# A change to a kernel

A Trainium2 kernel in raw Bass. Each change is traced through the code before it is run; then its result is given, and at the end why.

## The inputs

From the reference program:

~~~python
D_MODEL = 1024
BATCH = 1
SEQ = 512
DEPTH = 1
MIX_WIDTH = D_MODEL
SGU_WIDTH = MIX_WIDTH // 2
SGU_HEADS = 4
SGU_HEAD_DIM = SGU_WIDTH // SGU_HEADS
SGU_CHUNK = 128
RET_WIDTH = MIX_WIDTH - SGU_WIDTH
RET_HEADS = 4
RET_HEAD_DIM = RET_WIDTH // RET_HEADS
RET_CHUNK = 128
ROPE_BASE = 10000.0
IN_WIDTH = 2 * SGU_WIDTH + 4 * RET_WIDTH
IN_SPLITS = (SGU_WIDTH, 2 * SGU_WIDTH, 2 * SGU_WIDTH + RET_WIDTH,
             2 * SGU_WIDTH + 2 * RET_WIDTH, 2 * SGU_WIDTH + 3 * RET_WIDTH)
PEER_HEADS = 8
PEER_N_KEYS = 128
PEER_N_EXPERTS = PEER_N_KEYS * PEER_N_KEYS
PEER_TOPK = 16
PEER_QUERY_DIM = 256
PEER_KEY_DIM = PEER_QUERY_DIM // 2
PEER_TOKEN_BLOCK = 128
LN_EPS = 1e-5
GN_EPS = 1e-5
DEEPNORM_ALPHA = (2.0 * DEPTH) ** 0.25
DEEPNORM_BETA = (8.0 * DEPTH) ** -0.25
kernel_name = "hybrid_sgu_retention_peer_deepnorm"
_drawn_inputs = setup_inputs
def setup_inputs(seed: int = 0) -> dict:
    key = jax.random.key(seed)
    ks = jax.random.split(key, 20)
    f32 = jnp.float32
    nrm = lambda k, shape, scale: jax.random.normal(k, shape, f32) * scale
    base_decay = jnp.asarray(np.log(2.0 ** (5.0 + np.arange(RET_HEADS)) - 1.0), f32)
    return {
        "x": jax.random.normal(ks[0], (BATCH, SEQ, D_MODEL), f32),
        "w_in": nrm(ks[1], (DEPTH, D_MODEL, IN_WIDTH), D_MODEL ** -0.5),
        "sgu_ln_w": 1.0 + nrm(ks[2], (DEPTH, SGU_WIDTH), 0.02),
        "sgu_ln_b": nrm(ks[3], (DEPTH, SGU_WIDTH), 0.02),
        "sgu_w_s": nrm(ks[4], (DEPTH, SGU_HEADS, SGU_CHUNK, SGU_CHUNK), SGU_CHUNK ** -0.5),
        "sgu_b": 1.0 + nrm(ks[5], (DEPTH, SGU_HEADS, SGU_CHUNK), 0.02),
        "ret_decay_fwd": base_decay[None] + nrm(ks[6], (DEPTH, RET_HEADS), 0.05),
        "ret_decay_bwd": base_decay[None] + nrm(ks[7], (DEPTH, RET_HEADS), 0.05),
        "ret_gn_w": 1.0 + nrm(ks[8], (DEPTH, RET_WIDTH), 0.02),
        "w_out": nrm(ks[9], (DEPTH, MIX_WIDTH, D_MODEL), DEEPNORM_BETA * MIX_WIDTH ** -0.5),
        "ln1_w": 1.0 + nrm(ks[10], (DEPTH, D_MODEL), 0.02),
        "ln1_b": nrm(ks[11], (DEPTH, D_MODEL), 0.02),
        "peer_w_q": nrm(ks[12], (DEPTH, D_MODEL, PEER_HEADS * PEER_QUERY_DIM), D_MODEL ** -0.5),
        "peer_sub_keys": nrm(ks[13], (DEPTH, PEER_HEADS, 2, PEER_N_KEYS, PEER_KEY_DIM), PEER_KEY_DIM ** -0.5),
        "peer_u": nrm(ks[14], (DEPTH, PEER_N_EXPERTS, D_MODEL), D_MODEL ** -0.5),
        "peer_v": nrm(ks[15], (DEPTH, PEER_N_EXPERTS, D_MODEL), DEEPNORM_BETA),
        "ln2_w": 1.0 + nrm(ks[16], (DEPTH, D_MODEL), 0.02),
        "ln2_b": nrm(ks[17], (DEPTH, D_MODEL), 0.02),
    }
def setup_inputs(seed=0):
    import zlib
    import numpy as np
    out = dict(_drawn_inputs(seed))
    spreads = {}
    factors = {'sgu_ln_w': 3.209,
     'sgu_ln_b': 3.275,
     'sgu_b': 3.139,
     'ret_gn_w': 3.358,
     'ln2_w': 2.855,
     'ln2_b': 2.874}
    for name, (base, spread) in spreads.items():
        noise = np.random.default_rng([zlib.crc32(name.encode()), seed]).standard_normal(out[name].shape)
        drawn = base * np.exp(spread * noise) if base else spread * noise
        out[name] = __import__('jax').numpy.asarray(drawn.astype(out[name].dtype))
    for name, factor in factors.items():
        out[name] = (out[name] * factor).astype(out[name].dtype)
    return out
~~~

## The kernel

This version passes the check below. Parts that the changes do not touch are left out, as marked.

~~~python
import numpy as np
import concourse.bass as bass
from concourse import mybir
from contextlib import ExitStack
P = 128
SEQ, D = 512, 1024
NT = SEQ // P
KC = D // P
GW = 512
HEADS = 4
PH, TOPK, NK = 8, 16, 128
RING = 6
TILE0 = 4
ZSTAT_ROW = 272
GATHERED = 2
GUNITS = GATHERED * PH
DENSE = (NT - GATHERED) * P
HALF = NK // 2
DPAIRS = 4
FILL = list(range(16, HALF)) + list(range(16))
ROWS = GUNITS * TOPK
GROUPS = DENSE // 8
LAG = 2 * TOPK
EARLY = 6
EARLY_STEP = 16 * EARLY // GROUPS
LATE = HALF // 2 - EARLY
ROUND_ROW = 80
FIRST_ROWS = 3
QUARTER = HALF // 2
TEAMS = DENSE // 16
SPREAD = ((1, 0), (1, 1))
def team_rows(r, s):
    first = {(0, 1): ROUND_ROW + 1, (1, 0): ROUND_ROW + 31, (1, 1): ROUND_ROW + 61}[r, s]
    return [first + m * 15 // 8 for m in range(TEAMS)]
def teams_after(n):
    return [(r, s, m) for r, s in SPREAD for m, row in enumerate(team_rows(r, s)) if row == n]
def products_after(n):
    return [k for k in range(HALF // 2) if n == team_rows(1, 1)[0] + (k + 2) * 15 // 8]
def sequence(r, n):
    if n < HALF:
        return n if r == 0 else HALF + n - 2 * LATE if n >= 2 * LATE else 2 * HALF + 2 * EARLY + n
    return 2 * HALF * r + n + (2 * EARLY if r == 0 else 0)
SEQUENCE = sorted((sequence(r, n), r, n) for r in range(2) for n in range(0, 2 * HALF, 2))
def chosen_before(n):
    units = []
    if n % TOPK == 2 and n // TOPK + 2 < GUNITS:
        units.append(n // TOPK + 2)
    if n >= 8 and (n - 8) % 3 == 0 and (n - 8) // 3 < DENSE // P * PH:
        units.append(GUNITS + (n - 8) // 3)
    return units
BATCH = 4
WIDE = 4
PAIRS = WIDE * TOPK + (TOPK - WIDE) * WIDE
HEAD_ORDER = list(range(TILE0, PH)) + list(range(TILE0))
ALPHA = 2.0 ** 0.25
EPS = 1e-5
SCALE = float(P) ** -0.5
STRIP = 2 * SEQ - P
NEG = -3.0e38
PIECES = 2
GATE_SCALE = 2.0 ** 14
GV, GU, GQ, GK, GRV, GG = range(6)
GROUP_COL = {GV: 512, GU: 0, GQ: 1024, GK: 1536, GRV: 2048, GG: 2560}
WRING = 4
WPART = 4
def static_jobs():
    jobs = []
    def add(kind, *arg, by):
        jobs.append((kind, arg, by))
    def split(g, *parts):
        for c in parts:
            jobs.append(("split", (g, c), None))
    def transposed(t):
        add("xT", t, 0, by="dve")
        add("xT", t, 1, by="dve")
    transposed(0)
    split(GV, 0)
    transposed(1)
    split(GV, 1, 2, 3)
    for t in range(NT):
        add("gv", t, by="act")
        if t + 2 < NT:
            transposed(t + 2)
        if t in (1, 2):
            split(GU, 2 * (t - 1), 2 * (t - 1) + 1)
    add("wsT", by="act")
    for q in range(4):
        add("keysT", q, by="dve")
    for c in range(4):
        add("gu", c, by="act")
        if c < 2:
            split(GQ, 2 * c, 2 * c + 1)
    for h in range(HEADS):
        add("mix", h, by="dve")
    for i in range(2 * NT):
        w, t = divmod(i, NT)
        add("qk", w, t, by="dve")
        if i:
            add("qkT", *divmod(i - 1, NT), by="act")
        if t in (1, 2):
            split(GK + w, 2 * t - 2, 2 * t - 1)
    for t in range(NT):
        add("rv", t, by="act")
        if t == 0:
            add("qkT", 1, NT - 1, by="act")
        if t < 2:
            split(GG, 2 * t, 2 * t + 1)
    def score(h):
        for m in range(NT):
            add("score", h, m, by="dve")
    score(0)
    add("rg", 0, by="act")
    score(1)
    add("rg", 1, by="act")
    add("read", 0, by="dve")
    add("rg", 2, by="act")
    add("rg", 3, by="act")
    score(2)
    add("read", 1, by="dve")
    score(3)
    jobs.append(("norm", (1,), None))
    add("read", 2, by="dve")
    add("read", 3, by="dve")
    jobs.append(("norm", (3,), None))
    add("outA", 0, 0, by="dve")
    add("outA", 0, 1, by="dve")
    for h in range(HEADS):
        add("rT", h, by="act")
    front = len(jobs)
    for kind, *arg in (("out", 0, 0), ("out", 0, 1), ("outA", 1, 0), ("hT", 0, 0), ("hT", 0, 1),
                       ("query0", 0), ("keys0", 0), ("query0", 1), ("keys0", 1), ("outA", 1, 1),
                       ("out", 1, 0), ("out", 1, 1), ("out", 2, 0), ("out", 2, 1), ("query0", 2), ("keys0", 2),
                       ("out", 3, 0), ("out", 3, 1), ("query0", 3), ("keys0", 3),
                       ("hT", 1, 0), ("hT", 1, 1), ("hT", 2, 0), ("hT", 2, 1), ("hT", 3, 0), ("hT", 3, 1)):
        add(kind, *arg, by="dve" if kind in ("out", "outA") else "act")
    for t in range(GATHERED):
        jobs.append(("scale", (t,), None))
    for n in range(PH):
        add("query", n, 0, by="act")
        if n:
            add("keys", n - 1, 0, by="act")
        add("query", n, 1, by="act")
        if n:
            add("keys", n - 1, 1, by="act")
    add("keys", PH - 1, 0, by="act")
    add("keys", PH - 1, 1, by="act")
    during = {(0, 2): 0, (0, 9): 1, (0, 20): 2, (0, 28): 3, (1, 5): 8, (1, 12): 9, (1, 21): 10}
    def dense_first_half(r):
        for n in range(LATE if r == 1 else HALF // 2):
            if r == 1 and n < TEAMS:
                add("team", 1, 1, n, by="act")
                if n + 1 < TEAMS:
                    jobs.append(("onehot", (1, n + 1), None))
            add("act", r, n, by="act" if r == 0 else "dve")
            if (r, n) in during:
                jobs.append(("gelu", (during[r, n],), None))
            if (r, n) == (0, 24):
                jobs.append(("gates", (), None))
            if (r, n) == (0, 29):
                add("selT", 0, by="act")
                add("selT", 1, by="act")
    def gate_round():
        waiting = []
        for n in range(GROUPS):
            jobs.append(("half", (n,), None))
            while waiting and waiting[0] <= EARLY_STEP * (n - 1):
                add("act", 1, LATE + waiting.pop(0) // 16 - 1, by="dve")
            add("gate", n, by="dve")
            jobs.append(("early", (n,), None))
            if EARLY_STEP * (n + 1) // 16 > EARLY_STEP * n // 16:
                waiting.append(EARLY_STEP * (n + 1) // 16 * 16)
        for done in waiting:
            add("act", 1, LATE + done // 16 - 1, by="dve")
    def dense_second_half(r, units):
        for u in units:
            jobs.append(("gelu", (u,), None))
        if r == 0:
            jobs.append(("onehot", (0, 0), None))
        for n in range(HALF):
            if r == 0 and n >= QUARTER + 1 and (n - QUARTER) % 2:
                m = (n - QUARTER) // 2
                add("team", 1, 0, m, by="act")
                jobs.append(("onehot", divmod(m + 1, TEAMS), None))
                if m in between:
                    jobs.append(("gelu", (between[m],), None))
            jobs.append(("expert", (r, n), None))
    between = {1: 6, 9: 7}
    dense_first_half(0)
    gate_round()
    dense_second_half(0, range(4, 6))
    dense_first_half(1)
    dense_second_half(1, range(11, GUNITS))
    placed, used, n_front, n_score, n_late = [], [0] * 8, 0, 0, 0
    scoring = late = False
    for i, (kind, arg, by) in enumerate(jobs):
        if kind in ("split", "norm", "scale", "gelu", "gates", "expert", "onehot", "half", "early"):
            placed.append((kind, arg, by, None, None))
            continue
        if kind == "out" and arg[0] < 2:
            b, n = next((b, n) for k, a, _, b, n in placed if k == "outA" and a == arg)
            placed.append((kind, arg, by, b, n))
            continue
        scoring = scoring or kind == "score"
        b = n_front % 8
        n_front += 1
        late = late or kind == "outA"
        if kind == "outA":
            b = 2 * arg[0] + arg[1]
        elif kind == "read":
            b = 4 + arg[0]
        elif kind == "gate":
            b = 4 + arg[0] % 2
        elif kind == "act" and arg[0] == 1 and arg[1] >= LATE:
            b = 6 + arg[1] % 2
        elif scoring and not late:
            b = n_score % 4
            n_score += 1
        elif late:
            b = 4 + n_late % 4
            n_late += 1
        placed.append((kind, arg, by, b, used[b]))
        used[b] += 1
    return placed, used, front
def layer(nc, x, w_in, sgu_ln_w, sgu_ln_b, sgu_w_s, sgu_b, decay_fwd, decay_bwd, gn_w, w_out, ln1_w, ln1_b,
          w_q, sub_keys, peer_u, peer_v, ln2_w, ln2_b, rope, u_pairs, v_pairs, out):
    f32, i32 = mybir.dt.float32, mybir.dt.int32
    u32 = mybir.dt.uint32
    f32r = mybir.dt.float32r
    bf16 = mybir.dt.bfloat16
    f16 = mybir.dt.float16
    ALU, ACT = mybir.AluOpType, mybir.ActivationFunctionType
    AX = mybir.AxisListType
    JOBS, USED, FRONT = static_jobs()
    BANK = {(kind,) + arg: (b, n) for kind, arg, _, b, n in JOBS}
    TEAM = [("team",) + rs + (m,) for rs in SPREAD for m in range(TEAMS)]
    TEAM0 = {rs: k * TEAMS for k, rs in enumerate(SPREAD)}
    ctx = ExitStack()
    with ctx:
        def sb(name, shape, dt=f32):
            return ctx.enter_context(nc.sbuf_tensor(name, shape, dt))
        def sem(name):
            return ctx.enter_context(nc.semaphore(name))
        def parts(name, shape):
            with nc.sbuf_tensor(name, shape, f32r) as view:
                return view
        wparts = parts("weight_parts", [P, WRING * KC * GW])[:, :].rearrange("p (s k n) -> p s k n", s=WRING, k=KC)
        big = sb("big", [P, 16 * D])
        wring = big[:, :].rearrange("p (s k n) -> p s k n", s=WRING, k=KC)
        rows = big[:, :].rearrange("p (s n) -> p s n", n=D)
        urow = [rows[:, s, :] for s in range(RING)]
        vrow = [rows[:, 8 + s, :] for s in range(RING)]
        xlo = parts("x_lo", [P, NT * D])[:, :].rearrange("p (t k n) -> p t k n", t=NT, k=KC)
        xh = sb("xh", [P, NT * D])
        spare_acts = sb("spare_acts", [P, 1024])
        xhi = parts("x_hi", [P, KC * SEQ])[:, :].rearrange("p (k n) -> p k n", k=KC)
        xT = sb("xT", [P, KC, SEQ])
        def w_lo(g):
            return wparts[:, 2 * (g % 2), :, :]
        def w_hi(g):
            return wparts[:, 2 * (g % 2) + 1, :, :]
        def w_full(g):
            return wring[:, 2 * (g % 2), :, :]
        prob1 = big[:, 0:2048].rearrange("p (m n) -> p m n", m=NT)
        rnorm = big[:, 2048:4096].rearrange("p (h n) -> p h n", h=HEADS)
        y = sb("y", [P, NT * D])
        strip = y[:, 0:HEADS * STRIP].rearrange("p (h n) -> p h n", h=HEADS)
        pool_mem = sb("pool_mem", [P, 20480])
        S = pool_mem[:, 0:8192]
        mix1 = pool_mem[:, 8192:12288]
        qk1 = pool_mem[:, 12288:16384]
        lnp = pool_mem[:, 16384:18432].rearrange("p (a n) -> p a n", a=2)
        keysT = pool_mem[:, 18432:20480].rearrange("p (q n) -> p q n", q=2 * PH)
        X = pool_mem[:, 4096:20480].rearrange("p (i n) -> p i n", i=HALF)
        lnp2 = S[:, 0:2048].rearrange("p (a n) -> p a n", a=2)
        S4 = S.rearrange("p (t q n) -> p t q n", t=NT, q=2 * PH)
        rv = S[:, 0:2048].rearrange("p (t n) -> p t n", t=NT)
        gate = S[:, 2048:4096].rearrange("p (t n) -> p t n", t=NT)
        keys_raw = S[:, 2048:4096].rearrange("p (q n) -> p q n", q=2 * PH)
        gains = S[:, 4096:6144].rearrange("p (g n) -> p g n", g=4)
        prob0 = S[:, 6144:8192].rearrange("p (m n) -> p m n", m=NT)
        ws_raw = S[:, 6144:6656].rearrange("p (h n) -> p h n", h=HEADS)
        tmp = S[:, 6144:8192].rearrange("p (m n) -> p m n", m=NT)
        prob = [prob0, prob1]
        mixT = mix1.rearrange("p (k n) -> p k n", k=KC)
        vln = mixT[:, 4:8, :]
        ahead, behind = (mix1[:, 2048 + 1024 * i:2048 + 1024 * i + STRIP] for i in range(2))
        acc_rows = [y[:, t * D:(t + 1) * D] for t in range(GATHERED)]
        qh0 = y[:, 2 * D:2 * D + 512].rearrange("p (s q n) -> p s q n", s=2, q=2)
        qh = mix1[:, D:3 * D].rearrange("p (s q n) -> p s q n", s=2, q=2)
        qkT = qk1.rearrange("p (a h n) -> p a h n", a=2, h=HEADS)
        wq = qk1.rearrange("p (s k n) -> p s k n", s=2, k=KC)
        wr = sb("wr", [P, 1024])
        wsT = wr[:, 0:512].rearrange("p (h n) -> p h n", h=HEADS)
        ropet = wr[:, 512:1024].rearrange("p (t a n) -> p t a n", t=NT, a=2)
        xT1 = xT[:, :, :].rearrange("p k n -> p (k n)")
        hT = xT1.rearrange("p (a k n) -> p a k n", a=2, k=KC)
        dring = [y[:, 2048:4096], big[:, 6 * D:8 * D], big[:, 14 * D:16 * D], xT1[:, 0:2048]]
        ohj = wr[:, :].bitcast(f16).rearrange("p (b q n t) -> p b q n t", b=2, q=2, t=4)
        lookd = wr[:, :].bitcast(bf16)
        ohi = sb("ohi", [P, 2, 2, PIECES, HALF, 4], f16)
        grid = sb("grid", [P, NK, 4], f16)
        table = sb("table", [P, TOPK, TOPK], bf16)
        work = sb("work", [P, 512])
        lookg = work[:, 0:256].bitcast(bf16)
        ohi16 = ohi[:].rearrange("p b q c n t -> p b (q c n t)").rearrange(
            "p b (q c n t) -> p b q c n t", q=4, c=PIECES, t=4)
        alpha_ident = ohi[:].rearrange("p b q c n t -> p (b q c n t)")[:, 0:2 * P].bitcast(f32)
        eq16 = work[:, 0:256].bitcast(f16).rearrange("p (q n t) -> p q n t", q=4, t=4)
        eqi = [work[:, 256 * k:256 * k + 256].bitcast(f16).rearrange("p (q n t) -> p q n t", q=2, t=4)
               for k in range(2)]
        ident = sb("ident", [P, P])
        zstat = sb("zstat", [P, 5, 2])
        zsum, zmean, zvar, zscale, zshift = (zstat[:, k, :] for k in range(5))
        zsq = [pool_mem[:, 4096 + a * D:4096 + (a + 1) * D] for a in range(2)]
        iota = sb("iota", [P, NK])
        dec = sb("dec", [P, 10, 2 * HEADS])
        st = sb("st", [P, 8, 6])
        mv = sb("mv", [P, 8, 2])
        nw = sb("nw", [P, 4, 8])
        top = sb("top", [P, 2, TOPK])
        topi = sb("topi", [P, BATCH + 1, 2, TOPK], u32)
        pos = sb("pos", [P, BATCH + 1, TOPK], u32)
        posab = sb("posab", [P, BATCH, 2, TOPK], u32)
        topb = sb("topb", [P, BATCH, 2, TOPK, 4], bf16)
        posb = sb("posb", [P, BATCH, 2, TOPK], bf16)
        pick = sb("pick", [P, 2, TOPK])
        best = sb("best", [P, GUNITS, TOPK])
        idx = sb("idx", [P, GUNITS, TOPK], i32)
        negmax = sb("negmax", [P, GUNITS])
        esum = sb("esum", [P, GUNITS])
        rsum = sb("rsum", [P, GUNITS])
        dots = sb("dots", [P, 4, TOPK])
        wgt = sb("wgt", [P, 2, TOPK])
        sel = sb("sel", [P, 2, 2, PH, TOPK])
        ohl = sel[:].rearrange("p a b h k -> p (a b h k)").bitcast(f16).rearrange("p (q n t) -> p q n t", q=2, t=4)
        gated = sb("gated", [P, 2 * PH, TOPK])
        minus_key = gated[:].rearrange("p u k -> p (u k)")
        dsum = sb("dsum", [P, 2 * PH])
        selT = sb("selT", [P, 2, DENSE], f16)
        pieces = sb("pieces", [P, DENSE // 4, PIECES, 4], f16)
        gateT = [work[:, 256:512], work[:, 0:256]]
        early_acts = [xh[:, GATHERED * D + 512 * k:GATHERED * D + 512 * k + 512] for k in range(4)] + [
            spare_acts[:, 512 * k:512 * k + 512] for k in range(EARLY - 4)]
        ps = ctx.enter_context(nc.psum_tensor("ps", [P, 8, 512], f32))
        acc = [ps[:, 2 * k:2 * k + 2, :].rearrange("p a n -> p (a n)") for k in range(2)]
        full = [sem(f"bank_full{b}") for b in range(8)]
        free = [sem(f"bank_free{b}") for b in range(8)]
        s_x = [sem(f"x_loaded{t}") for t in range(NT)]
        s_w = [[sem(f"weights_loaded{s}_{c}") for c in range(WPART)] for s in range(2)]
        s_whi, s_gvlo, s_wlo = sem("weights_hi_ready"), sem("weights_gv_lo_ready"), sem("weights_lo_ready")
        s_wo = [sem(f"w_out_loaded{s}") for s in range(2)]
        s_wdone = sem("weights_used")
        s_ws, s_keys, s_rope = sem("ws_loaded"), sem("keys_loaded"), sem("rope_loaded")
        s_gain, s_dec, s_ln = sem("gains_loaded"), sem("decay_loaded"), sem("ln_loaded")
        s_const = sem("constants_ready")
        s_xhi, s_xT = sem("xT_hi_ready"), sem("xT_ready")
        s_wsT, s_keysT = sem("wsT_ready"), sem("keysT_ready")
# ... lines 358 to 395 left out
        def w_low(engine, g, c):
            ks = slice(c * KC // WPART, (c + 1) * KC // WPART)
            return engine.tensor_tensor(w_lo(g)[:, ks, :], w_full(g)[:, ks, :], w_hi(g)[:, ks, :].bitcast(f32),
                                        ALU.subtract)
        block = ctx.enter_context(nc.Block())
        @block.sync
        def _(sp):
            def load_group(g, parts=range(WPART)):
                if g >= 2:
                    sp.wait_ge(s_wdone, g - 1)
                c0, n = GROUP_COL[g], KC // WPART
                for c in parts:
                    sp.dma_start(w_full(g)[:, c * n:(c + 1) * n, :], w_in3[:, c * n:(c + 1) * n, c0:c0 + GW]
                                 ).then_inc(s_w[g % 2][c], 16)
            def load_x(t):
                sp.dma_start(xh[:, t * D:(t + 1) * D], x[0, t * P:(t + 1) * P, :]).then_inc(s_x[t], 16)
# ... lines 412 to 442 left out
            def load_pair(p):
# ... lines 444 to 448 left out
                elif p == 3:
                    sp.wait_ge(s_wqd, TILE0 + PH)
                elif p >= DPAIRS:
                    _, r0, n0 = SEQUENCE[p - DPAIRS]
                    if n0 >= HALF:
                        sp.wait_ge(s_vblkd, r0 * HALF + n0 - HALF + 2)
                    else:
                        bank, used_ = BANK["act", r0, n0 // 2]
                        sp.wait_ge(full[bank], used_ + 1)
                if n < HALF:
                    src = u_pairs[(r * HALF + (FILL[n] if r == 0 else n)) // 2]
                else:
                    src = v_pairs[(r * HALF + n - HALF) // 2]
                sp.dma_start(dring[p % DPAIRS], src).then_inc(s_blk[p % DPAIRS], 16)
            for p in range(HALF + EARLY):
                load_pair(p)
            sp.wait_ge(s_best, PH)
            sp.dma_start(lnp2[:, 0, :], ln2_w[0].partition_broadcast(P)).then_inc(s_ln, 16)
            sp.dma_start(lnp2[:, 1, :], ln2_b[0].partition_broadcast(P)).then_inc(s_ln, 16)
# ... lines 468 to 501 left out
            def gather_u(n):
                u, e = divmod(n, TOPK)
                if e == 0:
                    pool.wait_ge(s_idx, u + 1)
                if n >= RING:
                    pool.wait_ge(s_dot, n - RING + 1)
                nc.gpsimd.indirect_dma_start(urow[n % RING], None, peer_u2,
                                             bass.IndirectOffsetOnAxis(ap=idx[:, u, e:e + 1], axis=0)
                                             ).then_inc(s_u[n % RING], 16)
            def gather_v(n):
                u, e = divmod(n, TOPK)
                if n == 0:
                    pool.wait_ge(s_wdone, 8)
                if n >= RING:
                    pool.wait_ge(s_vadd, n - RING + 1)
                nc.gpsimd.indirect_dma_start(vrow[n % RING], None, peer_v2,
                                             bass.IndirectOffsetOnAxis(ap=idx[:, u, e:e + 1], axis=0)
                                             ).then_inc(s_v[n % RING], 16)
# ... lines 520 to 525 left out
        def _(act):
            A = nc.scalar
            def copy(dst, src):
                return A.activation(dst, src, ACT.Copy)
            def exps(u):
                act.wait_ge(s_best, u + 1)
                A.activation(best[:, u, :], best[:, u, :], ACT.Exp, bias=negmax[:, u:u + 1],
                             accum_out=esum[:, u:u + 1]).then_inc(s_exp, 1)
# ... lines 534 to 536 left out
            for kind, arg, by, b, n in JOBS:
# ... lines 538 to 556 left out
                if kind == "onehot":
# ... lines 558 to 564 left out
                    continue
                if kind == "gelu":
                    u = arg[0]
                    exps(u)
# ... lines 569 to 575 left out
                if kind == "split":
# ... lines 577 to 580 left out
                    continue
                if by != "act" and kind not in ("xT", "act"):
                    continue
                act.wait_ge(full[b], n + 1)
# ... lines 585 to 630 left out
                elif kind == "query":
                    n_, p = arg
                    t0 = 0 if HEAD_ORDER[n_] >= TILE0 else 1
                    copy(qh[:, n_ % 2, p, t0 * P:], bank[:, t0 * P:]).then_inc(free[b], 1)
                    A.drain().then_inc(s_qh, 1)
                elif kind == "keys":
                    n_, p = arg
                    h = HEAD_ORDER[n_]
                    t0 = 0 if h >= TILE0 else 1
                    copy(S4[:, t0:, 2 * h + p, :], bank4[:, t0:, :]).then_inc(free[b], 1)
                    A.drain().then_inc(s_sc, 1)
                elif kind == "act" and arg[0] == 0:
                    n_ = arg[1]
                    i = FILL[2 * n_]
                    if i == 0:
                        act.wait_ge(s_chosen, 2 * PH)
                    if i == 48:
                        act.wait_ge(s_h, 2 * NT)
# ... lines 649 to 695 left out
        def _(dve):
            V = nc.vector
            fence = V.drain
            def rstd(var, n, post=None):
# ... lines 700 to 711 left out
                for _ in range(3):
                    fence()
                    if n == 1:
                        V.scalar_tensor_tensor(a, r, neg_half, r, ALU.mult, ALU.mult)
                    else:
                        V.tensor_tensor(a, r, r, ALU.mult)
                        fence()
# ... lines 719 to 723 left out
            def layer_norm(z, w, b, done=None, known=0):
# ... lines 725 to 731 left out
                for i in range(n):
# ... lines 733 to 735 left out
                    last = V.scalar_tensor_tensor(z[:, c], z[:, c], r, b[:, c], ALU.mult, ALU.add)
                    if done is not None and i < n - 1:
                        last.then_inc(done, 1)
                return last
# ... lines 740 to 861 left out
            def residual(t, half):
                b, n = BANK["out", t, half]
                if half == 0:
                    dve.wait_ge(s_x[t], 32)
                dve.wait_ge(full[b], n + 1)
                z = xh[:, t * D + half * 512:t * D + half * 512 + 512]
                V.scalar_tensor_tensor(z, z, ALPHA, ps[:, b, :], ALU.mult, ALU.add).then_inc(free[b], 1)
            def first_norm(t, known=0):
                fence()
                layer_norm(xh[:, t * D:(t + 1) * D], lnp[:, 0, :], lnp[:, 1, :], s_h, known).then_inc(s_h, 1)
            def top16(src, values, index, spare):
                V.max(values[:, 0:8], src)
                fence()
                V.max_index(index[:, 0:8], values[:, 0:8], src)
                V.match_replace(spare, values[:, 0:8], src, NEG)
                fence()
                V.max(values[:, 8:16], spare)
                fence()
                V.max_index(index[:, 8:16], values[:, 8:16], spare)
            def choose(scores, values, slot, pruned):
                cand = work[:, 0:PAIRS if pruned else 256]
                spare = work[:, 256:512]
                for p in range(2):
                    top16(scores[:, p, :], top[:, p, :], topi[:, slot, p, :], spare[:, p * NK:(p + 1) * NK])
                fence()
                for a0, a1, width in ((0, WIDE, TOPK), (WIDE, TOPK, WIDE)) if pruned else ((0, TOPK, TOPK),):
                    c = a0 * TOPK
                    a = top[:, 0, a0:a1].unsqueeze(2).broadcast_to([P, a1 - a0, width])
# ... lines 890 to 892 left out
                fence()
                top16(cand, values, pos[:, slot, :], spare[:, 0:cand.shape[-1]])
                fence()
            def positions():
                p = posb[:, 0, :, :]
                V.tensor_scalar(posab[:, 0, 0, :], pos[:, BATCH, :], 4, None, ALU.logical_shift_right)
                V.tensor_scalar(posab[:, 0, 1, :], pos[:, BATCH, :], 15, None, ALU.bitwise_and)
                fence()
                V.tensor_copy(p, posab[:, 0])
# ... lines 902 to 935 left out
            def choose_gathered(u):
                t, h = divmod(u, PH)
                if t == 0 and h < TILE0:
                    dve.wait_ge(s_sc0, h + 1)
                elif t == 0:
                    dve.wait_ge(s_sc, 2 * (h - TILE0) + 2)
                else:
                    dve.wait_ge(s_sc, 2 * PH)
                choose(S4[:, t, 2 * h:2 * h + 2, :], best[:, u, :], BATCH, False)
                positions()
# ... lines 946 to 949 left out
            def choose_dense(n):
                i, a = divmod(n, 2)
                h = HEAD_ORDER[i]
                dve.wait_ge(s_sc, 2 * i + 2)
                choose(S4[:, GATHERED + a, 2 * h:2 * h + 2, :], gated[:, a * PH + h, :], n % BATCH, True)
                fence().then_inc(s_chosen, 1)
                if n % BATCH == BATCH - 1:
                    pruned_positions()
                    look_up(slice(0, BATCH), lookd,
                            lambda s: sel[:, s % 2, :, HEAD_ORDER[(n - BATCH + 1 + s) // 2], :])
            def dense_offsets():
                V.tensor_copy(dsum[:], gated[:, :, 0])
                fence()
                V.tensor_tensor(gated[:], gated[:], dsum[:].unsqueeze(2).broadcast_to([P, 2 * PH, TOPK]),
                                ALU.subtract).then_inc(s_off, 1)
            def dense_gates():
                dve.wait_ge(s_dexp, 1)
                V.tensor_reduce(dsum[:], gated[:], AX.X, ALU.add)
                fence()
                V.tensor_scalar(dsum[:], dsum[:], 1.0 / GATE_SCALE, None, ALU.mult)
                fence()
                V.reciprocal(dsum[:], dsum[:])
                fence()
                V.tensor_tensor(gated[:], gated[:], dsum[:].unsqueeze(2).broadcast_to([P, 2 * PH, TOPK]),
                                ALU.mult).then_inc(s_gates, 1)
            def product_row(n):
                u, e = divmod(n, TOPK)
                dve.wait_ge(s_u[n % RING], 16 * (1 + n // RING))
                V.tensor_tensor_reduce(out=urow[n % RING], in0=urow[n % RING],
                                       in1=xh[:, u // PH * D:(u // PH + 1) * D], scale=1.0, scalar=0.0,
                                       op0=ALU.mult, op1=ALU.add, accum_out=dots[:, u % 4, e:e + 1]).then_inc(s_dot, 1)
            def weights(u):
                dve.wait_ge(s_exp, u + 1)
                V.reciprocal(rsum[:, u:u + 1], esum[:, u:u + 1])
                fence()
                dve.wait_ge(s_gel, u + 1)
                V.scalar_tensor_tensor(wgt[:, u % 2, :], dots[:, u % 4, :], rsum[:, u:u + 1], best[:, u, :],
                                       ALU.mult, ALU.mult)
                fence()
            def add_row(n):
                u, e = divmod(n, TOPK)
                t = u // PH
                if n == 0:
                    dve.wait_ge(s_y, GATHERED)
                if e == 0:
                    weights(u)
                dve.wait_ge(s_v[n % RING], 16 * (1 + n // RING))
                V.scalar_tensor_tensor(acc_rows[t], vrow[n % RING], wgt[:, u % 2, e:e + 1], acc_rows[t],
                                       ALU.mult, ALU.add).then_inc(s_vadd, 1)
                fence()
            def both(part, width):
                return part.unsqueeze(1).broadcast_to([P, 2, width, 4])
            def spread(row, n, width):
                return selT[:, row, 8 * n:8 * n + 8].rearrange("p (q t) -> p q t", q=2).unsqueeze(2).broadcast_to(
                    [P, 2, width, 4])
            def first_key(n):
                V.tensor_tensor(eqi[n % 2], spread(0, n, HALF), both(grid[:, 0:HALF, :], HALF), ALU.is_equal)
            def gate_rows(n):
                if n + 1 < GROUPS:
                    first_key(n + 1)
                V.tensor_tensor(ohj[:, n % 2, 0:1], spread(1, n, NK)[:, 0:1], both(grid[:], NK)[:, 0:1], ALU.is_equal)
                V.tensor_tensor(ohi[:, n % 2].rearrange("p q c n t -> p q c (n t)"),
                                eqi[n % 2].rearrange("p q n t -> p q (n t)").unsqueeze(2).broadcast_to(
                                    [P, 2, PIECES, HALF * 4]),
                                pieces[:, 2 * n:2 * n + 2].rearrange("p q c t -> p (q c) t").unsqueeze(2).broadcast_to(
                                    [P, 2 * PIECES, HALF, 4]), ALU.mult)
                fence().then_inc(s_oh, 1)
# ... lines 1017 to 1033 left out
            def gate_pieces():
                for c in range(PIECES):
                    piece = pieces[:, :, c, :]
                    whole, rest = (gateT[k % 2].rearrange("p (g t) -> p g t", t=4) for k in (c, c + 1))
                    V.tensor_copy(piece, whole)
                    if c < PIECES - 1:
                        fence()
                        V.tensor_tensor(rest, whole, piece, ALU.subtract)
                    fence()
            def dense_weights(n):
                b, used_ = BANK["gate", n]
                dve.wait_ge(full[b], used_ + 1)
                if n == 0:
                    dve.wait_ge(s_act, 1)
                x3 = X[:, :, 8 * n:8 * n + 8]
                V.scalar_tensor_tensor(x3, ps[:, b, :].rearrange("p (t i) -> p i t", t=8), 1.0 / GATE_SCALE, x3,
                                       ALU.mult, ALU.mult).then_inc(free[b], 1)
            def gated_gelu(n):
                b, _ = BANK["act", 1, n]
                if n % TEAMS == 0:
                    dve.wait_ge(s_gx, n // TEAMS + 1)
                x3 = X[:, 2 * n:2 * n + 2, :]
                if n >= LATE:
                    dve.wait_ge(s_early, n - LATE + 1)
                    V.tensor_tensor(x3, early_acts[n - LATE].rearrange("p (i n) -> p i n", i=2), x3, ALU.mult
                                    ).then_inc(s_earlyd, 1)
                    return
                dve.wait_ge(s_gl, n + 1)
                V.tensor_tensor(x3, ps[:, b, :].rearrange("p (i n) -> p i n", i=2), x3, ALU.mult).then_inc(free[b], 1)
            def dense_scale():
                dve.wait_ge(s_zvar, 1)
                V.tensor_scalar(zvar[:], zvar[:], 1.0 / D, None, ALU.mult)
                r = rstd(zvar[:], 2)
                V.tensor_copy(zscale[:], r)
                V.tensor_tensor(zshift[:], zmean[:], r, ALU.mult)
                fence().then_inc(s_zstat, 1)
            def dense_outputs():
                for k in range(4):
                    dve.wait_ge(s_zn, k + 1)
                    z = xh[:, (2 * GATHERED + k) * 512:(2 * GATHERED + k + 1) * 512]
                    c = slice(k % 2 * 512, (k % 2 + 1) * 512)
                    V.tensor_tensor(z, z, lnp2[:, 0, c], ALU.mult)
                    fence()
                    V.tensor_tensor(z, z, lnp2[:, 1, c], ALU.add).then_inc(s_zout, 1)
            def finish(z):
                return layer_norm(z, lnp2[:, 0, :], lnp2[:, 1, :], s_ln2)
# ... lines 1080 to 1100 left out
            for n in range(ROWS + LAG):
                for c in chosen_before(n) if n < ROWS else ():
                    if c < GUNITS:
                        choose_gathered(c)
                    else:
                        choose_dense(c - GUNITS)
                if n == 54:
                    dense_offsets()
                if n == 67:
                    dense_gates()
                if n == ROUND_ROW:
                    dve.wait_ge(s_selT, 2)
                    gate_pieces()
# ... lines 1114 to 1129 left out
                if n == ZSTAT_ROW:
                    dense_scale()
                if n == PH * TOPK + LAG:
                    dve.wait_ge(s_ln, 64)
                    finish(acc_rows[0]).then_inc(s_ln2, 1)
# ... lines 1135 to 1138 left out
        def _(pe):
            T = nc.tensor
            def product(dst, lhs, rhs, n):
                for i in range(n):
                    last = T.matmul(dst, lhs(i), rhs(i), start=(i == 0), stop=(i == n - 1))
                return last
            def project(dst, g, first, x_of, w_of, x_left=True):
                xs, ws = (lambda k: x_of(xhi4, k), lambda k: x_of(xlo, k)), (w_hi(g), w_lo(g))
                for n, (xp, wp) in enumerate(((0, 0), (1, 0), (0, 1))):
                    for k in range(KC):
                        if first and k % (KC // WPART) == 0 and n != 1:
# ... lines 1150 to 1152 left out
                            elif g == GV:
                                pe.wait_ge(s_gvlo, c + 1)
                            else:
                                pe.wait_ge(s_wlo, WPART * (g - 1) + c + 1)
                        a, b_ = xs[xp](k), w_of(ws[wp], k)
                        last = T.matmul(dst, *((a, b_) if x_left else (b_, a)),
                                        start=(n == 0 and k == 0), stop=(n == 2 and k == KC - 1))
                return last
            def project_tokens(dst, g, t):
                return project(dst, g, t == 0, lambda x_, k: x_[:, t, k, :], lambda w_, k: w_[:, k, :])
            def group(half):
                pe.wait_ge(s_wo[half], 16)
                return wring[:, 2 + half, :, :]
            xhi4 = xhi.rearrange("p k (t n) -> p t k n", t=NT)
            def block_of(r, n):
                pair, side = divmod(sequence(r, n), 2)
                pe.wait_ge(s_blk[pair % DPAIRS], 16 * (1 + pair // DPAIRS))
                return dring[pair % DPAIRS][:, side * D:(side + 1) * D]
            pe.wait_ge(s_const, 3)
            for kind, arg, by, b, n in JOBS:
                if kind in ("split", "norm", "scale", "gelu", "gates", "onehot", "half"):
                    continue
                if kind == "early":
                    for m in range(EARLY_STEP * arg[0], EARLY_STEP * (arg[0] + 1)):
# ... lines 1177 to 1180 left out
                        cols = block_of(1, 2 * n_ + q).rearrange("p (k n) -> p k n", k=KC)
                        last = T.matmul(ps[:, b, q * DENSE:(q + 1) * DENSE], cols[:, k, :], hT[:, 1, k, :],
                                        start=(k == 0), stop=(k == KC - 1))
                        if q == 1 and k == KC - 1:
# ... lines 1185 to 1188 left out
                if kind == "expert":
# ... lines 1190 to 1204 left out
                    continue
                if n and not (kind == "out" and arg[0] < 2):
                    pe.wait_ge(free[b], n)
                bank = ps[:, b, :]
# ... lines 1209 to 1253 left out
                elif kind in ("rv", "rg"):
                    t = arg[0]
                    last = project_tokens(bank, GRV if kind == "rv" else GG, t)
                    used = t == NT - 1
                elif kind == "score":
# ... lines 1259 to 1316 left out
                elif kind == "query":
                    i_, p = arg
                    n_ = TILE0 + i_
                    t0 = 0 if HEAD_ORDER[i_] >= TILE0 else 1
                    if p == 0:
                        pe.wait_ge(s_wq[n_ % 2], 16 * (n_ // 2 + 1))
# ... lines 1323 to 1328 left out
                elif kind == "keys":
                    i_, p = arg
                    h = HEAD_ORDER[i_]
                    pe.wait_ge(s_qh, 2 * i_ + p + 1)
                    for t in range(0 if h >= TILE0 else 1, NT):
                        last = T.matmul(bank4[:, t, :], qh[:, i_ % 2, p, t * P:(t + 1) * P],
                                        keysT[:, 2 * h + p, :], start=True, stop=True)
                elif kind == "act":
                    r, n_ = arg
                    for q in range(2):
                        cols = block_of(r, 2 * n_ + q).rearrange("p (k n) -> p k n", k=KC)
                        last = product(bank[:, q * DENSE:(q + 1) * DENSE], lambda k: cols[:, k, :],
                                       lambda k: hT[:, 1, k, :], KC)
                elif kind == "selT":
# ... lines 1343 to 1351 left out
                    T.transpose(bank4[:, 1, :], sel[:, a, 1].rearrange("p h k -> p (h k)"), ident[:])
                    last = T.transpose(bank4[:, 2, :], gated[:, a * PH:(a + 1) * PH, :].rearrange("p h k -> p (h k)"),
                                       ident[:])
                elif kind == "gate":
# ... lines 1356 to 1364 left out
                elif kind == "team":
                    r, s, m = arg
                    g = TEAM0[r, s] + m
                    for t in range(16):
                        hot = ohj[:, g % 2] if t < 8 else ohl
                        if t == 0:
                            pe.wait_ge(s_oh, GROUPS + g + 1)
# ... lines 1372 to 1387 left out
_INS = ["x", "w_in", "sgu_ln_w", "sgu_ln_b", "sgu_w_s", "sgu_b", "ret_decay_fwd", "ret_decay_bwd", "ret_gn_w",
        "w_out", "ln1_w", "ln1_b", "peer_w_q", "peer_sub_keys", "peer_u", "peer_v", "ln2_w", "ln2_b"]
def kernel(**inputs):
# ... lines 1391 to 1396 left out
    for name in _INS:
        a = _np.ascontiguousarray(inputs[name])
        arrays[f"in_{name}_dram"] = a
        args.append(nc.dram_tensor(f"in_{name}_dram", a.shape, _mybir.dt.from_np(a.dtype), kind="ExternalInput").ap())
# ... lines 1401 to 1406 left out
    args.append(nc.dram_tensor("rope_dram", table.shape, _mybir.dt.float32, kind="ExternalInput").ap())
    blocks = _np.ascontiguousarray(inputs["peer_u"][0].reshape(NK, NK, KC, P).transpose(0, 3, 2, 1))
    pairs = (blocks, inputs["peer_v"][0].reshape(NK, NK, D))
    for name, table in zip(("u_pairs_dram", "v_pairs_dram"), pairs):
        table = _np.ascontiguousarray(table.reshape(HALF, 2, P, D).transpose(0, 2, 1, 3).reshape(HALF, P, 2 * D))
        arrays[name] = table
        args.append(nc.dram_tensor(name, table.shape, _mybir.dt.float32, kind="ExternalInput").ap())
    out = nc.dram_tensor("out_dram", (1, SEQ, D), _mybir.dt.float32, kind="ExternalOutput").ap()
# ... lines 1415 to 1418 left out
~~~

## The check

Each version is built for the chip and then run in the instruction-level simulator with its race detector on. The run must end, and the outputs must be finite and agree with the reference within bounds. A version can fail by a data race, a semaphore race, a deadlock, NaN or inf, wrong values, a read of memory that it has not written, or a refusal by the build. The simulator fills memory that was never written with NaN and refuses most reads of bytes that still belong to an earlier tile. The race detector takes semaphore waits and drains, with what follows from them, as order. Queue order serves between TensorE's matmuls and transposes, except in the row-tile case below; on another engine it does not order a compute instruction's write after an earlier compute instruction's read, whatever the distance. It also counts as data races, when nothing orders them, two engines on one PSUM bank and 32-partition quadrant, reads included; two matmuls from different row tiles of one tiling mode into one bank and quadrant; and two Pool instructions in which different Q7 cores both read or both write the same 16 partitions, the cores being counted from each operand's start partition. A wait on an engine's compute instruction covers its earlier compute instructions. Most reads of SBUF or PSUM bytes last written under another tensor's name are refused, padding included.

## Change 1, to the kernel above

~~~diff
--- before.py
+++ after.py
@@ -24,8 +24,9 @@
 EARLY = 6
 EARLY_STEP = 16 * EARLY // GROUPS
 LATE = HALF // 2 - EARLY
-ROUND_ROW = 80
+ROUND_ROW = 84
 FIRST_ROWS = 3
+CHOICES_ROW = 24
 QUARTER = HALF // 2
 TEAMS = DENSE // 16
 SPREAD = ((1, 0), (1, 1))
@@ -45,8 +46,8 @@
     units = []
     if n % TOPK == 2 and n // TOPK + 2 < GUNITS:
         units.append(n // TOPK + 2)
-    if n >= 8 and (n - 8) % 3 == 0 and (n - 8) // 3 < DENSE // P * PH:
-        units.append(GUNITS + (n - 8) // 3)
+    if n >= CHOICES_ROW and (n - CHOICES_ROW) % 2 == 0 and (n - CHOICES_ROW) // 2 < DENSE // P * PH:
+        units.append(GUNITS + (n - CHOICES_ROW) // 2)
     return units
 BATCH = 4
 WIDE = 4
@@ -136,6 +137,8 @@
     for t in range(GATHERED):
         jobs.append(("scale", (t,), None))
     for n in range(PH):
+        if n == 4:
+            jobs.append(("gelu", (0,), None))
         add("query", n, 0, by="act")
         if n:
             add("keys", n - 1, 0, by="act")
@@ -144,7 +147,7 @@
             add("keys", n - 1, 1, by="act")
     add("keys", PH - 1, 0, by="act")
     add("keys", PH - 1, 1, by="act")
-    during = {(0, 2): 0, (0, 9): 1, (0, 20): 2, (0, 28): 3, (1, 5): 8, (1, 12): 9, (1, 21): 10}
+    during = {(0, 2): 1, (0, 12): 2, (0, 26): 3, (1, 5): 8, (1, 12): 9, (1, 21): 10}
     def dense_first_half(r):
         for n in range(LATE if r == 1 else HALF // 2):
             if r == 1 and n < TEAMS:
@@ -154,7 +157,7 @@
             add("act", r, n, by="act" if r == 0 else "dve")
             if (r, n) in during:
                 jobs.append(("gelu", (during[r, n],), None))
-            if (r, n) == (0, 24):
+            if (r, n) == (0, 21):
                 jobs.append(("gates", (), None))
             if (r, n) == (0, 29):
                 add("selT", 0, by="act")
~~~

### Trace

1. The hunks, in order.
 - `ROUND_ROW` goes from 80 to 84. This moves `gate_pieces`, the `s_selT` wait, `team_rows` and `products_after`.
 - `CHOICES_ROW = 24` is new, and `chosen_before` now places the 16 dense choices at 24, 26, ..., 54 instead of 8, 11, ..., 53. This touches `work`, `top`, `topi`, `pos`, `gated`, `sel` and `s_chosen`.
 - A `gelu` job for unit 0 goes before query 4 on ScalarE. This touches `best`, `dots`, `s_exp` and `s_gel`.
 - `during` moves units 1, 2 and 3 to `(0,2)`, `(0,12)` and `(0,26)`.
 - The `gates` job moves from after act (0,24) to after act (0,21). This touches `gated`, `s_off` and `s_dexp`.

2. Dense choices against `dense_offsets`. At n = 54, (54-24)//2 = 15, so `choose_dense(15)` runs at the start of that row and `if n == 54: dense_offsets()` comes after it. `choose` ends in a fence, and `fence().then_inc(s_chosen, 1)` follows. All 16 rows of `gated` are therefore written and drained before `dsum` is copied. This closes.

3. Row collisions. At n = 34 and n = 50, `choose_gathered` (units 4 and 5) runs first, then `choose_dense` (5 and 13). Gathered units use slot `BATCH` and dense ones `n % BATCH`, so `topi` and `pos` stay apart. `top16` fences before `match_replace` is followed by the next `max`, and the `cand` write has a fence before it. `look_up` and `pruned_positions` are partly left out. The printed lines show no conflict.

4. Can gelu 0 before query 4 deadlock? `exps(0)` needs `s_best` at 1. Its wait on the dots is left out, but its need is product rows 0 to 15. On VectorE those rows include `choose_gathered(2)` at n = 2, which waits `s_sc0` at 3. The `keys0` jobs precede all queries on ScalarE and PE. The first `s_sc` wait is now at row 24 (`s_sc >= 2`), beyond row 15. Nothing that rows 0 to 15 need in the printed lines comes from a ScalarE job after gelu 0. No cycle.

5. Can the other moved gelus deadlock? `weights(u)` runs at row 16u+32.
 - Unit 1 is needed at row 48 and follows act (0,2).
 - Unit 2 is needed at row 64 and follows act (0,12).
 - `gates` after act (0,21) needs `s_off` from row 54, and `dense_gates` at row 67 waits for it.
 - act (0,24) has `FILL[48] = 0` and waits `s_chosen` at 16, reached at row 54.
 - Unit 3 follows act (0,26), needs rows through 63, and is wanted at row 80.
 Every ScalarE need is an earlier row than the VectorE wait, so this is acyclic.

6. Later rows with the shifted round.
 - `team_rows(1,0)` runs 115 to 143. Gelu 6, after team 1 (row 116), is needed at 128; gelu 7, after team 9 (115+16 = 131), is needed at 144.
 - `team_rows(1,1)` runs 145 to 173. Gelu 8 follows team 5 (row 154) and the one-hot of team 6 (row 156), and is needed at 160. Gelu 9 follows team 12 (row 167) and is needed at 176.
 - The last product row is 145 + 33*15//8 = 206, before 272.
 Margins shrink by four rows, but the order holds.

7. What lives in `work` around the shifted round? `gateT = [work[:, 256:512], work[:, 0:256]]`. At `ROUND_ROW` the code does `dve.wait_ge(s_selT, 2)` and then `gate_pieces()`, whose c = 0 trip takes `whole` from `gateT[0]` and copies it straight into `pieces`. No VectorE line writes `gateT[0]` between that wait and that copy, so its content must come from the job behind `s_selT`. That is the `selT` job, `by="act"`, for which PE transposes `gated` into `bank4[:, 2, :]`. ScalarE therefore fills `work[:, 256:512]`; the exact copy line is left out, but the reader fixes its destination.

8. Which VectorE accesses to `work` fall between that fill and its use? The transposes need `gated` after `dense_gates` at row 67. `choose_gathered` runs at n % 16 == 2: row 66 takes unit 6 and row 82 takes unit 7 (82//16 + 2 = 7 < 16). With `ROUND_ROW` at 80, row 66 came before the fill and row 82 after its consumption. With 84, row 82 falls inside the interval from row 67 to row 84.

9. What does row 82 write? `choose(..., BATCH, False)` sets `cand = work[:, 0:256]` and `spare = work[:, 256:512]`. `top16` runs `V.match_replace(spare, ...)` into 256:384 for p = 0 and 384:512 for p = 1, then over the whole 256:512 for the 256 candidates. Those are exactly the bytes of `gateT[0]`, on all partitions.

10. Does anything order the two engines there? The only VectorE wait for the fill is `s_selT >= 2` at row 84, after the writes of row 82. In the other direction, ScalarE's last printed tie to VectorE before `selT` is gelu 3, whose dots end at row 63, and PE's need of `gated` ends at row 67. `exps(3)` needs `s_best` at 4, while unit 7 would give 8; the first gelu demanding more, unit 4, stands after `selT` and the gate round. At row 80 `weights(3)` waits only `s_exp` and `s_gel` at 4, from gelu 3, which sits after act (0,26), before act (0,27) to (0,29) and `selT`. So ScalarE's write and VectorE's `match_replace` writes and `V.max` reads of row 82 are unordered in the printed lines. The Trainium skill's overview says that the engines run independently and synchronise only through semaphores.

11. Consequences. If ScalarE lands first, row 82 replaces the gates with scores and `pieces` are wrong. If it lands during the choice, unit 7's candidates are corrupted. If it lands afterwards, the values survive, but the accesses are still unordered, which the race detector reports on every schedule.

12. Weighing. The dense-choice move, the gelu moves and the gates move close on order. The `ROUND_ROW` shift puts `choose_gathered(7)` between the fill of `gateT[0]` and `gate_pieces`. Wrong values depend on timing, while the missing order does not. The forecast is a data race on `work` between ScalarE and VectorE.

Verdict before the run: it fails with a data race (chance of passing: 7 in 100).

### Result

The version produced NaN or inf.

~~~text
NonfiniteError: pieces has 1024 nonfinite elements, 3.125%
~~~

## Trying a fix

Steps 7 to 9 found it. In `pieces`, 1024 is 128 partitions times the eight NEG values that row 82's last `match_replace` leaves in `gateT[0]`; 3.125% is 8 of 256 columns. `ROUND_ROW = 84` admits that choice. The repair must consume the gates before row 82.

~~~diff
--- before.py
+++ after.py
@@ -25,5 +25,5 @@
 EARLY_STEP = 16 * EARLY // GROUPS
 LATE = HALF // 2 - EARLY
-ROUND_ROW = 84
+ROUND_ROW = 80
 FIRST_ROWS = 3
 CHOICES_ROW = 24
~~~

`gate_pieces` at row 80 reads `gateT[0]` before unit 7's choice at row 82, and row 66's choice precedes `dense_gates` at row 67. The gate and team rows return to positions that passed. The gates job and gelu 3 need only rows through 63, so the `s_selT` wait at row 80 can be met. The later dense choices, ending at row 54, and the moved gelus stay; a race in left-out lines is the remaining risk. Chance of passing: 86 in 100.

The patched version passed the check.

The passing run confirms that with the round back at row 80 the fault is gone. Nothing ran on a chip. The patch cures it and gives up one line of the change, the later round; the moved choices and gelus stay. "The repair must consume the gates before row 82" is too strong: the choice of unit 7 could instead move out of the interval between fill and reader.

## Why change 1 failed

The rule comes from the code: a buffer shared by two uses must not be rewritten between its fill and its reader. Before the change, `ROUND_ROW = 80` kept this for `work[:, 256:512]`, with a choice on either side of the interval. That the filler is the ScalarE `selT` job is likely; its copy line is left out. A chip would be harmed too whenever the fill lands before the choice, since VectorE destroys the gates in its own program order.

The trace in hindsight. Steps 7 to 9 found the right bytes and row. The forecast of step 12 was wrong: it rested on step 11's "the race detector reports on every schedule", which the run does not bear out, and ranked the missing order first. That assumed that a race report would precede any check of values. The result shows NaN or inf instead; whether the race would also be reported was not seen.

Step 11 also called the overwritten content merely "scores", which suggests finite wrong values. Step 9 had quoted `match_replace` into `spare` without its fill value. `NEG = -3.0e38`, the call `V.match_replace(spare, values[:, 0:8], src, NEG)` and the `f16` of `pieces` together show an overflow in the cast, so the nonfinite values were there to be predicted. Step 11's third case, in which a late fill saves the values, did not happen in this run.

To carry over. When a change moves the fill, the reader or another user of a shared scratch buffer, list which other writes of it now fall between its fill and its last read. Then follow the exact values they leave there, sentinels such as `NEG` included, into the consumer's dtype.
